# A change to a kernel

A Trainium2 kernel in Tile. Each change is traced through the code before it is run; then its result is given, and at the end why.

## The inputs

From the reference program:

~~~python
D_MODEL = 2048
BATCH = 1
SEQ = 256
DEPTH = 1
CHUNK = 64
Q_BLOCK = 128
MIX_WIDTH = D_MODEL
DIFF_HEADS = 4
DIFF_QK_DIM = 128
DIFF_V_DIM = 2 * DIFF_QK_DIM
DIFF_WIDTH = DIFF_HEADS * DIFF_V_DIM
GMLP_CHUNK = 128
GMLP_GROUPS = 8
GMLP_GROUP_DIM = 128
GMLP_WIDTH = GMLP_GROUPS * GMLP_GROUP_DIM
IN_DIM = 3 * DIFF_HEADS * 2 * DIFF_QK_DIM // 2 * 2 // 2 * 1 + 0
IN_DIM = 2 * (DIFF_HEADS * 2 * DIFF_QK_DIM) + DIFF_WIDTH + 2 * GMLP_WIDTH
NUM_BUCKETS = 32
MAX_DISTANCE = 128
FFN_HIDDEN = ((8 * D_MODEL // 3 + 255) // 256) * 256
PLE_DIM = 256
EPS = 1e-6
NEG_INF = -1e30
N_META = 16
POOL_WIDTH = D_MODEL
POOL_WINDOWS = (2, 4, 8, 16)
N_POOL_GROUPS = len(POOL_WINDOWS)
POOL_GROUP = POOL_WIDTH // N_POOL_GROUPS
CONV_WIDTH = D_MODEL
CONV_K = 3
N_BRANCHES = 2
FFN_HIDDEN_2 = ((8 * D_MODEL // 3 + 255) // 256) * 256
IN_PROJ_WIDTH = POOL_WIDTH + 3 * CONV_WIDTH + N_BRANCHES * D_MODEL
_drawn_inputs = setup_inputs
def setup_inputs(seed=0):
    out = dict(first_inputs(seed))
    for name, value in second_inputs(seed + 1).items():
        if name != "x":
            out[name + "_2"] = value
    return out
def setup_inputs(seed=0):
    import zlib
    import numpy as np
    out = dict(_drawn_inputs(seed))
    spreads = {}
    factors = {'lambda_k1': 2.957,
     'lambda_q2': 2.884,
     'gmlp_ln_b': 7.168,
     'norm_mix_g_2': 2.977,
     'b_gate_2': 8.0,
     'pool_scale_2': 30.933,
     'norm_ffn_g_2': 14.984,
     'norm_final_g_2': 7.719}
    for name, (base, spread) in spreads.items():
        noise = np.random.default_rng([zlib.crc32(name.encode()), seed]).standard_normal(out[name].shape)
        drawn = base * np.exp(spread * noise) if base else spread * noise
        out[name] = __import__('jax').numpy.asarray(drawn.astype(out[name].dtype))
    for name, factor in factors.items():
        out[name] = (out[name] * factor).astype(out[name].dtype)
    return out
~~~

## The kernel

This version passes the check below.

~~~python
import contextlib
import math
import numpy as np
import concourse.bass as bass
import concourse.tile as tile
from concourse import mybir
F32 = mybir.dt.float32
F32R = mybir.dt.float32r
I32 = mybir.dt.int32
AF = mybir.ActivationFunctionType
ALU = mybir.AluOpType
AX = mybir.AxisListType
P = 128
T = 256
D = 2048
KD = D // P
META = 16
TM = META + T
H = 4
HID = 5632
BLOCKS = (16, 16, 12)
EPS = 1e-6
NEG = -1e30
STEP = 1024
CHUNK = 2048
AHEAD = 3
RAW_BUFS = 4
COLS = {}
_n = 0
for _name, _w in (
    ("attn_g", 16), ("ffn_g", 16), ("fin_g", 16), ("mix_g2", 16), ("ffn_g2", 16),
    ("pool_s", 16), ("b_gate", 32), ("conv", 48), ("fin_g2", 16), ("subln", 2), ("lam", 4),
    ("ln_g", 8), ("ln_b", 8),
):
    COLS[_name] = (_n, _n + _w)
    _n += _w
NCOLS = _n
def plan():
    units = []
    def a(kind, w, c0, kt, k0=0, nc=256, **kw):
        units.append(dict(kind=kind, w=w, c0=c0, kt=kt, k0=k0, nc=nc, **kw))
    for j in range(2):
        a("v", "w_in", 2048 + 512 * j, 16, nc=512, j=j)
    for j in range(2):
        a("zg", "w_in", 4096 + 512 * j, 16, nc=512, j=j)
    for h in range(H):
        a("q", "w_in", 256 * h, 16, h=h)
        a("k", "w_in", 1024 + 256 * h, 16, h=h)
    for p in range(4):
        a("zu", "w_in", 3072 + 256 * p, 16, p=p)
    for p in range(8):
        a("out", "w_out", 256 * p, 16, p=p)
    t0 = 0
    for b, n in enumerate(BLOCKS):
        for p in range(n // 2):
            c = t0 * P + 256 * p
            a("w1", "ffn_w1", c, 16, p=p)
            a("w3", "ffn_w3", c, 16, p=p)
        for p in range(8):
            a("w2", "ffn_w2", 256 * p, n, k0=t0 * P, p=p, last=b == len(BLOCKS) - 1)
        t0 += n
    for p in range(8):
        a("up", "pl_w_up", 256 * p, 2, p=p)
        a("gate", "pl_w_gate", 256 * p, 16, p=p)
    for g in range(4):
        for q in range(2):
            a("u2", "w_in_2", 512 * g + 256 * q, 16, g=g, p=2 * g + q)
        for q in range(2):
            a("ga2", "w_in_2", 8192 + 512 * g + 256 * q, 16, p=2 * g + q)
        for q in range(2):
            a("pool2", "pool_w_2", 256 * q, 4, k0=512 * g, g=g, p=2 * g + q)
    for p in range(8):
        a("gc2", "w_in_2", 4096 + 256 * p, 16, p=p)
        a("v2", "w_in_2", 6144 + 256 * p, 16, p=p)
        a("gb2", "w_in_2", 2048 + 256 * p, 16, p=p)
    for p in range(8):
        a("gbr2", "w_in_2", 10240 + 256 * p, 16, p=p)
    for p in range(8):
        a("conv2", "conv_out_w_2", 256 * p, 16, p=p)
    for p in range(8):
        a("o2", "w_o_2", 256 * p, 16, p=p)
    t0 = 0
    for b, n in enumerate(BLOCKS):
        for p in range(n // 2):
            c = t0 * P + 256 * p
            a("w1b", "w_gate_up_2", c, 16, p=p)
            a("w3b", "w_gate_up_2", HID + c, 16, p=p)
        for p in range(8):
            a("w2b", "w_down_2", 256 * p, n, k0=t0 * P, p=p, last=b == len(BLOCKS) - 1)
        t0 += n
    steps = []
    for u in units:
        per = min(STEP // u["nc"], u["kt"])
        u["steps"] = u["kt"] // per
        for i in range(u["steps"]):
            steps.append(dict(u=u, i=i, kt=i * per, nk=per, size=per * u["nc"]))
    chunks = []
    for n, s in enumerate(steps):
        if n < 2 or not chunks or chunks[-1]["size"] + s["size"] > CHUNK or n == 2:
            off = chunks[-1]["off"] + P * chunks[-1]["size"] if chunks else 0
            chunks.append(dict(off=off, size=0))
        s["chunk"], s["at"] = len(chunks) - 1, chunks[-1]["size"]
        chunks[-1]["size"] += s["size"]
    return units, steps, chunks
def t5_buckets():
    rel = np.arange(-255, 128)
    n = np.abs(rel)
    edges = [8, 12, 16, 23, 32, 46, 64, 91]
    large = np.zeros_like(n) + 7
    for e in edges:
        large += n >= e
    return np.where(rel > 0, 16, 0) + np.where(n < 8, n, np.minimum(large, 15))
class Kernel:
    def __init__(self, tc, a, out):
        self.tc, self.nc, self.a, self.out = tc, tc.nc, a, out
        self.units, self.steps, self.chunks = plan()
    def col(self, name, i, n=1):
        o = COLS[name][0] + i
        return self.cols[:, o:o + n]
    def tmp(self, shape, tag, bufs=2, dt=F32):
        return self.tp.tile(shape, dt, tag=tag, name=tag, bufs=bufs)
    def misc(self):
        return self.pm.tile([P, 512], F32, tag="misc", name="misc", bufs=2)
    def rsqrt(self, m, out):
        v = self.nc.vector
        t = self.tmp([P, META], "ct", 1)[:, :m.shape[1]]
        v.tensor_scalar(t.bitcast(I32), m.bitcast(I32), 1, None, ALU.logical_shift_right)
        v.tensor_scalar(out.bitcast(I32), t.bitcast(I32), -1, 0x5F3759DF, ALU.mult, ALU.add)
        for _ in range(3):
            v.tensor_tensor(t, out, out, ALU.mult)
            v.scalar_tensor_tensor(t, t, -0.5, m, ALU.mult, ALU.mult)
            v.scalar_tensor_tensor(out, t, 1.5, out, ALU.add, ALU.mult)
    def few(self, name, n=2):
        return self.tmp([P, META], name, 2)[:, :n]
    def sums(self, parts):
        m = self.misc()
        for tt in range(2):
            for i, (x, w) in enumerate(parts):
                self.nc.tensor.matmul(m[:, 2 * tt:2 * tt + 2], x[:, tt * P:(tt + 1) * P], self.sel[:, w],
                                      start=i == 0, stop=i == len(parts) - 1)
        return m[:, 0:4].rearrange("p (t s) -> p s t", s=2)
    def root(self, m, scale):
        a, r = self.few("ca"), self.few("cr")
        self.nc.vector.tensor_scalar(a, m, scale, EPS, ALU.mult, ALU.add)
        self.rsqrt(a, r)
        return r
    def diagonal(self, r):
        d = self.tmp([P, 2, P], "dg", 2)
        for tt in range(2):
            self.nc.vector.tensor_scalar(d[:, tt], self.ident, r[:, tt:tt + 1], None, ALU.mult)
        return d
    def spread(self, d):
        m = self.misc()
        self.nc.tensor.matmul(m[:, :T].rearrange("p (a b) -> p a b", b=P), self.ones, d, start=True, stop=True)
        return m[:, :T]
    def norm_at(self, steps, parts, scale, dst):
        w = {}
        def first():
            w["m"] = self.sums(parts())
        def second():
            w["r"] = self.root(w["m"][:, 0], scale)
            w["d"] = self.diagonal(w["r"])
        def third():
            w["s"] = self.spread(w["d"])
        def fourth():
            self.nc.scalar.activation(dst, w["s"], AF.Copy)
        for n, fn in zip(steps, (first, second, third, fourth)):
            self.later(n, fn, fn is second or (fn is fourth and n > steps[2]))
        return w
    def both(self, x, w=0):
        return [(x[:, 0], w), (x[:, 1], w)]
    def square_last(self):
        sq = self.tmp([P, 2, T], "sq")
        self.nc.scalar.activation(sq, self.h[7], AF.Square)
        return sq
    def bc(self, ap, n):
        return ap.unsqueeze(1).to_broadcast([P, n, ap.shape[-1]])
    def split(self, hi, lo, src):
        self.nc.scalar.activation(hi, src, AF.Copy)
        self.nc.vector.tensor_tensor(lo, src, hi.bitcast(F32), ALU.subtract)
    def split_scaled(self, hi, lo, src, g):
        self.nc.scalar.activation(hi, src, AF.Identity, scale=g)
        self.nc.vector.scalar_tensor_tensor(lo, src, g, hi.bitcast(F32), ALU.mult, ALU.subtract)
    def xs_mv(self, kt):
        return self.xs[kt // 2][:, kt % 2]
    def gs_mv(self, kt, a=META):
        return self.gs[kt // 2][:, kt % 2, :, a:]
    def gs_x(self, p):
        return self.gs[p][:, :, :, META:]
    def split_pair(self, d, src):
        self.split(d[:, :, 0], d[:, :, 1], src)
    def load(self, c):
        ch = self.chunks[c]
        t = self.wp.tile([P, CHUNK], F32, tag="raw", name="raw", bufs=RAW_BUFS)
        n = ch["size"]
        src = self.a["w"][ch["off"]:ch["off"] + P * n].rearrange("(p l) -> p l", l=n)
        self.nc.sync.dma_start(t[:, :n], src)
        self.raw[c] = t
    def split_step(self, n):
        s = self.steps[n]
        src = self.raw[s["chunk"]][:, s["at"]:s["at"] + s["size"]]
        hi = self.wp.tile([P, STEP], F32R, tag="hi", name="hi", bufs=AHEAD + 1)[:, :s["size"]]
        lo = self.wp.tile([P, STEP], F32R, tag="lo", name="lo", bufs=AHEAD + 1)[:, :s["size"]]
        self.split(hi, lo, src)
        s["hi"] = hi.rearrange("p (k c) -> p k c", c=s["u"]["nc"])
        s["lo"] = lo.rearrange("p (k c) -> p k c", c=s["u"]["nc"])
    def acc(self):
        return self.pa.tile([P, 2, 512], F32, tag="acc", name="acc", bufs=3)
    def mm(self, n):
        s = self.steps[n]
        u = s["u"]
        if s["i"] == 0:
            u["ps"] = self.acc()
        if u is self.units[-1]:
            u.setdefault("all", []).append(s)
            return
        ps, hi, lo = u["ps"], s["hi"], s["lo"]
        kind = u["kind"]
        matmul = self.nc.tensor.matmul
        for j in range(s["nk"]):
            kt = s["kt"] + j
            first, last = kt == 0, kt == u["kt"] - 1
            if kind in ("v", "zg"):
                for tt in range(2):
                    x = self.xs_mv(kt)
                    xh, xl = (x[:, i, tt * P:(tt + 1) * P] for i in range(2))
                    matmul(ps[:, tt, :], xh, hi[:, j, :], start=first, stop=False)
                    matmul(ps[:, tt, :], xh, lo[:, j, :], start=False, stop=False)
                    matmul(ps[:, tt, :], xl, hi[:, j, :], start=False, stop=last)
                continue
            for m in range(2):
                self.mm_one(u, s, j, m)
    def mm_one(self, u, s, j, m):
        kind, ps, hi, lo = u["kind"], u["ps"], s["hi"], s["lo"]
        matmul = self.nc.tensor.matmul
        kt = s["kt"] + j
        first, last = kt == 0, kt == u["kt"] - 1
        wh = hi[:, j, m * P:(m + 1) * P]
        wl = lo[:, j, m * P:(m + 1) * P]
        if kind in ("u2", "gc2", "v2"):
            a = 0 if kind == "u2" else META - 2
            x = self.gs_mv(kt, a)
            o = ps[:, m, 0:TM - a]
            matmul(o, wh, x[:, 0, :], start=first, stop=False)
            matmul(o, wh, x[:, 1, :], start=False, stop=False)
            matmul(o, wl, x[:, 0, :], start=False, stop=last)
            return
        x = self.src[kind](u, kt)
        matmul(ps[:, m, :], wh, x, start=first, stop=False)
        matmul(ps[:, m, T:], wl, x[:, 0, :], start=False, stop=last)
    def whole(self, ps, out):
        b = self.tmp([P, 2, T], "half")
        self.nc.scalar.activation(b, ps[:, :, T:], AF.Copy)
        self.nc.vector.tensor_tensor(out, ps[:, :, :T], b, ALU.add)
    def whole_r(self, ps, out, r):
        self.whole(ps, out)
        self.nc.vector.tensor_tensor(out, out, self.bc(r, 2), ALU.mult)
    def add_residual(self, ps, p):
        h = self.h[p]
        self.nc.vector.tensor_tensor(h, ps[:, :, :T], h, ALU.add)
        self.nc.vector.tensor_tensor(h, ps[:, :, T:], h, ALU.add)
    def squares(self, p, acc):
        h = self.h[p]
        if p == 0:
            self.nc.gpsimd.tensor_tensor(acc, h, h, ALU.mult)
        else:
            sq = self.tmp([P, 2, T], "sq")
            self.nc.gpsimd.tensor_tensor(sq, h, h, ALU.mult)
            self.nc.gpsimd.tensor_tensor(acc, acc, sq, ALU.add)
    def at(self, n, fn, first=False):
        fns = self.hooks.setdefault(n, [])
        fns.insert(0 if first else len(fns), fn)
    def run(self):
        tc, nc = self.tc, self.nc
        with contextlib.ExitStack() as ctx:
            pool = lambda name, **kw: ctx.enter_context(tc.tile_pool(name=name, bufs=1, **kw))
            self.wp, self.cp, self.tp = pool("weights"), pool("const"), pool("temps")
            self.pa = pool("pacc", space=bass.MemoryType.PSUM)
            self.pm = pool("pmisc", space=bass.MemoryType.PSUM)
            ctx.enter_context(tc.manual_schedule())
            self.raw, self.hooks = {}, {}
            self.src = {}
            xs = lambda u, kt: self.xs_mv(kt)
            gs = lambda u, kt: self.gs_mv(kt)
            for k in ("q", "k", "zu", "w1", "w3", "gate", "conv2", "w1b", "w3b"):
                self.src[k] = xs
            for k in ("out", "w2", "ga2", "gb2", "gbr2", "o2", "w2b"):
                self.src[k] = gs
            self.src["up"] = lambda u, kt: self.pt[:, kt]
            self.src["pool2"] = lambda u, kt: self.xs_mv(4 * u["g"] + kt)
            self.block1 = tc.tile_pool(name="block1", bufs=1)
            self.b1 = self.block1.__enter__()
            self.prologue()
            loaded = 0
            n_steps = len(self.steps)
            for n in range(-AHEAD, n_steps):
                ahead = n + AHEAD
                if ahead < n_steps:
                    while loaded < len(self.chunks) and loaded < self.steps[ahead]["chunk"] + RAW_BUFS:
                        for fn in self.hooks.pop(("load", loaded), []):
                            fn()
                        self.load(loaded)
                        loaded += 1
                    for fn in self.hooks.pop(("split", ahead), []):
                        fn()
                    self.split_step(ahead)
                if n < 0:
                    continue
                self.n = n
                self.mm(n)
                for fn in self.hooks.pop(("mm", n), []):
                    fn()
                s = self.steps[n]
                if s["i"] == s["u"]["steps"] - 1:
                    getattr(self, "ev_" + s["u"]["kind"])(s["u"])
                for fn in self.hooks.pop(n, []):
                    fn()
            assert not self.hooks, list(self.hooks)
            self.block2.__exit__(None, None, None)
    def later(self, steps, fn, first=False):
        if steps:
            self.at(self.n + steps, fn, first)
        else:
            fn()
    def prologue(self):
        nc, a = self.nc, self.a
        cp, b1 = self.cp, self.b1
        self.cols = cp.tile([P, NCOLS], F32, name="cols")
        self.ones = cp.tile([P, P], F32, name="ones")
        self.xs = [cp.tile([P, 2, 2, T], F32R, name=f"xs{i}") for i in range(8)]
        self.gs = [cp.tile([P, 2, 2, TM], F32R, name=f"gs{i}") for i in range(8)]
        hs = [cp.tile([P, 4, T], F32, name=f"h{i}") for i in range(4)]
        self.h = [hs[i // 2][:, 2 * (i % 2):2 * (i % 2) + 2] for i in range(8)]
        self.r = cp.tile([P, TM], F32, name="r")
        self.r1 = cp.tile([P, T], F32, name="r1")
        self.acc1 = cp.tile([P, 2, T], F32, name="acc1")
        self.acc2 = cp.tile([P, 2, T], F32, name="acc2")
        self.gg = cp.tile([P, KD], F32, name="gg")
        self.gf2 = cp.tile([P, KD], F32, name="gf2")
        self.rtok = cp.tile([P, 2], F32, name="rtok")
        self.ident = cp.tile([P, P], F32, name="ident")
        self.sel = cp.tile([P, 4, 2], F32, name="sel")
        self.v = b1.tile([P, 2, 1024], F32, name="v")
        self.vn = b1.tile([P, 2, 1024], F32, name="vn")
        self.bias = b1.tile([P, H, T], F32, name="bias")
        self.wst = b1.tile([P, 8, P], F32, name="wst")
        self.bsb = b1.tile([P, 8, P], F32, name="bsb")
        self.rwb = b1.tile([P, 8, P], F32, name="rwb")
        self.subg = b1.tile([P, 2], F32, name="subg")
        self.nlam = b1.tile([P, 1], F32, name="nlam")
        nc.vector.memset(self.ones, 1.0)
        nc.vector.memset(self.sel, 1.0)
        nc.vector.memset(self.sel[:, 0, 1:2], 0.0)
        nc.vector.memset(self.sel[:, 1, 0:1], 0.0)
        nc.scalar.dma_start(self.cols, a["cols"])
        nc.scalar.activation(self.nlam, self.ones[:, 0:1], AF.Copy)
        x = a["x"].rearrange("p (k t) -> p k t", t=T)
        def load_x(p):
            nc.sync.dma_start(self.h[p], x[:, 2 * p:2 * p + 2])
        def prep_x(p):
            self.split_h(self.xs[p], p, self.col("attn_g", 2 * p, 2))
            self.squares(p, self.acc1)
        for p in range(8):
            self.at(("load", (p + 2) // 2 if p > 1 else p), lambda p=p: load_x(p))
            self.at(("split", p), lambda p=p: prep_x(p))
        def norm_x():
            w = self.norm_at((0, 1, 2, 3), lambda: self.both(self.acc1), 1.0 / D, self.r[:, META:])
            self.later(1, lambda: nc.vector.tensor_copy(self.rtok, w["r"]))
        self.at(7, lambda: self.later(1, norm_x))
        def consts1():
            nc.scalar.dma_start(self.wst, a["wst"].rearrange("p (g i) -> p g i", i=P))
            nc.scalar.dma_start(self.bsb, a["bs"].partition_broadcast(P).rearrange("p (g i) -> p g i", i=P))
        self.at(2, lambda: nc.scalar.dma_start(self.ident, a["cst"][:, 0:P]))
        self.at(8, consts1)
        self.at(12, self.consts2)
        self.at(15, self.lam)
        self.at(16, self.bias1)
        self.at(20, self.gate_rows)
        self.at(24, self.meta)
    def consts2(self):
        nc, a = self.nc, self.a
        b1 = self.b1
        self.jm = b1.tile([P, P], F32, name="jm")
        self.oh = b1.tile([P, 384], F32, tag="at", name="oh")[:32]
        self.rb = b1.tile([32, H], F32, name="rb")
        mt = b1.tile([P, 2, T], F32, tag="o", name="mt", bufs=2)
        self.mt, self.msq = (mt[:, i].rearrange("p (k t) -> p k t", t=META) for i in range(2))
        nc.scalar.dma_start(self.rb, a["rel"])
        nc.scalar.dma_start(self.oh, a["onehot"])
        nc.scalar.dma_start(self.jm, a["cst"][:, P:2 * P])
        nc.scalar.dma_start(self.mt, a["meta"].rearrange("p (k t) -> p k t", t=META))
    def lam(self):
        nc, b1 = self.nc, self.b1
        pr = b1.tile([P, 2], F32, name="lam")
        nc.vector.tensor_tensor(pr, self.col("lam", 0, 2), self.col("lam", 2, 2), ALU.mult)
        m = self.misc()
        nc.tensor.matmul(m[:, 0:2], self.ones, pr, start=True, stop=True)
        e = b1.tile([P, 2], F32, name="lame")
        nc.scalar.activation(e, m[:, 0:2], AF.Exp)
        init = 0.8 - 0.6 * math.exp(-0.0)
        nc.vector.scalar_tensor_tensor(self.nlam, e[:, 1:2], init, e[:, 0:1], ALU.subtract, ALU.subtract)
        nc.vector.tensor_scalar(self.subg, self.col("subln", 0, 2), 1.0 - init, None, ALU.mult)
        nc.vector.tensor_tensor(self.gg, self.col("fin_g", 0, KD), self.col("mix_g2", 0, KD), ALU.mult)
        nc.vector.tensor_tensor(self.gf2, self.col("fin_g", 0, KD), self.col("fin_g", 0, KD), ALU.mult)
        nc.vector.tensor_copy(self.sel[:, 2:4, 1], self.gf2[:, KD - 2:])
    def bias1(self):
        nc = self.nc
        m = self.misc()
        nc.tensor.matmul(m[:H, :384], self.rb, self.oh, start=True, stop=True)
        t = self.b1.tile([P, 384], F32, tag="att", name="tb")[:H]
        nc.scalar.activation(t, m[:H, :384], AF.Copy)
        d = self.a["scratch"]
        nc.scalar.dma_start(d, t)
        mh = self.b1.tile([P, H, T], F32, tag="qk", name="mh")
        src = bass.AP(tensor=d.tensor, offset=d.offset, ap=[[1, P], [384, H], [1, T]])
        nc.scalar.dma_start(mh, src)
        def rest():
            for i in range(2):
                m = self.misc()
                mv = m.rearrange("p (h k) -> p h k", k=T)
                nc.tensor.matmul(mv, self.jm, mh[:, 2 * i:2 * i + 2], start=True, stop=True)
                nc.scalar.activation(self.bias[:, 2 * i:2 * i + 2], mv, AF.Copy)
            nc.vector.memset(self.bias[0:64, :, 192:T], NEG)
        self.later(4, rest)
    def gate_rows(self):
        self.nc.vector.memset(self.wst[64:P, :, 0:64], 0.0)
        for i in range(2):
            m = self.misc()
            mv = m.rearrange("p (g i) -> p g i", i=P)
            self.nc.tensor.matmul(mv, self.ones, self.wst[:, 4 * i:4 * i + 4], start=True, stop=True)
            for g in range(4 * i, 4 * i + 4):
                self.nc.vector.scalar_tensor_tensor(self.rwb[:, g], mv[:, g - 4 * i], self.col("ln_b", g), self.bsb[:, g],
                                                    ALU.mult, ALU.add)
    def meta(self):
        nc = self.nc
        mt, sq = self.mt, self.msq
        nc.gpsimd.tensor_tensor(sq, mt, mt, ALU.mult)
        s = self.b1.tile([P, META], F32, name="ms")
        nc.vector.tensor_reduce(s, sq.rearrange("p k t -> p t k"), AX.X, ALU.add)
        m = self.misc()
        nc.tensor.matmul(m[:, :META], self.ones, s, start=True, stop=True)
        a = self.few("ca", META)
        nc.vector.tensor_scalar(a, m[:, :META], 1.0 / D, EPS, ALU.mult, ALU.add)
        self.rsqrt(a, self.r[:, :META])
        g = self.col("mix_g2", 0, KD)
        nc.vector.tensor_tensor(sq, mt, g.unsqueeze(2).to_broadcast([P, KD, META]), ALU.mult)
        for i in range(8):
            d = self.gs[i][:, :, :, :META]
            s = sq[:, 2 * i:2 * i + 2]
            nc.gpsimd.tensor_copy(d[:, :, 0], s)
            nc.gpsimd.tensor_tensor(d[:, :, 1], s, d[:, :, 0].bitcast(F32), ALU.subtract)
    def ev_v(self, u):
        def out():
            for tt in range(2):
                self.nc.scalar.activation(self.v[:, tt, 512 * u["j"]:512 * u["j"] + 512], u["ps"][:, tt], AF.Copy,
                                          scale=self.rtok[:, tt:tt + 1])
        if u["j"] == 0:
            self.later(3, out)
        else:
            out()
    def ev_zg(self, u):
        nc, j = self.nc, u["j"]
        if j == 0:
            self.st = [self.b1.tile([P, 2, 6], F32, name=f"st{tt}") for tt in range(2)]
        for tt in range(2):
            g = self.vn[:, tt, 512 * j:512 * j + 512]
            nc.scalar.activation(g, u["ps"][:, tt], AF.Gelu_apprx_tanh, scale=self.rtok[:, tt:tt + 1])
            nc.vector.bn_stats(self.st[tt][:, j], g)
        if j == 0:
            return
        mv = self.b1.tile([P, 2, 2], F32, name="mv")
        for tt in range(2):
            nc.vector.bn_aggr(mv[:, tt], self.st[tt].rearrange("p a b -> p (a b)"))
        r = self.root(mv[:, :, 1], 1.0)
        for tt in range(2):
            t = self.vn[:, tt]
            nc.vector.tensor_scalar(t, t, mv[:, tt, 0:1], r[:, tt:tt + 1], ALU.subtract, ALU.mult)
    def whole_pool(self, ps, out):
        self.whole(ps, out)
        self.nc.gpsimd.tensor_tensor(out, out, self.bc(self.r[:, META:], 2), ALU.mult)
    def ev_q(self, u):
        self.qk = self.b1.tile([P, 4, T], F32, tag="qk", name="qk")
        self.whole_pool(u["ps"], self.qk[:, 0:2])
    def ev_k(self, u):
        qk, h = self.qk, u["h"]
        self.whole_pool(u["ps"], qk[:, 2:4])
        self.attention(qk, h)
    def attention(self, qk, h):
        nc = self.nc
        v, s, t = nc.vector, nc.scalar, nc.tensor
        b1 = self.b1
        q, k = qk[:, 0:2], qk[:, 2:4]
        parts = ((0, P), (P, 384))
        w = {}
        def scores():
            s0 = self.misc()[:, :2 * P].rearrange("p (m k) -> p m k", k=P)
            s1 = self.misc().rearrange("p (m k) -> p m k", k=T)
            for m in range(2):
                t.matmul(s0[:, m], q[:, m, :P], k[:, m, :P], start=True, stop=True)
            for m in range(2):
                t.matmul(s1[:, m], q[:, m, P:], k[:, m], start=True, stop=True)
            w["s"] = s0, s1
        def softmax():
            lg = w["lg"] = b1.tile([P, 2, 384], F32, tag="lg", name="lg")
            mx, sm = (b1.tile([P, 4], F32, tag=g, name=g) for g in ("mx", "sm"))
            w["mx"], w["sm"] = mx, sm
            b = self.bias[:, h]
            for i, (a, e) in enumerate(parts):
                v.scalar_tensor_tensor(lg[:, :, a:e], w["s"][i], P ** -0.5, self.bc(b[:, P:] if i == 0 else b, 2),
                                       ALU.mult, ALU.add)
                v.tensor_reduce(mx[:, 2 * i:2 * i + 2], lg[:, :, a:e], AX.X, ALU.max)
            v.tensor_scalar(mx, mx, -1.0, None, ALU.mult)
        def exps():
            lg, mx, sm = w["lg"], w["mx"], w["sm"]
            for i, (a, e) in enumerate(parts):
                for m in range(2):
                    c = slice(2 * i + m, 2 * i + m + 1)
                    s.activation(lg[:, m, a:e], lg[:, m, a:e], AF.Exp, bias=mx[:, c], accum_out=sm[:, c])
        def mix():
            lg, sm = w["lg"], w["sm"]
            v.reciprocal(sm, sm)
            at = w["at"] = b1.tile([P, 384], F32, tag="at", name="at")
            for i, (a, e) in enumerate(parts):
                s0, s1 = (sm[:, 2 * i + m:2 * i + m + 1] for m in range(2))
                v.tensor_scalar(s1, s1, self.nlam, None, ALU.mult)
                v.tensor_scalar(at[:, a:e], lg[:, 0, a:e], s0, None, ALU.mult)
                v.scalar_tensor_tensor(at[:, a:e], lg[:, 1, a:e], s1, at[:, a:e], ALU.mult, ALU.add)
        def turn():
            m = w["t"] = self.misc()
            for i in range(3):
                t.transpose(m[:, i * P:(i + 1) * P], w["at"][:, i * P:(i + 1) * P], self.ident)
        def turned():
            w["att"] = b1.tile([P, 384], F32, tag="att", name="att")
            s.activation(w["att"], w["t"][:, :384], AF.Copy)
        def values():
            m = w["v"] = self.misc().rearrange("p (e t) -> p e t", t=T)
            for e in range(2):
                c = slice(256 * h + P * e, 256 * h + P * (e + 1))
                t.matmul(m[:, e], self.v[:, 0, c], w["att"][:, :T], start=True, stop=False)
                t.matmul(m[:, e, P:], self.v[:, 1, c], w["att"][:, T:], start=False, stop=True)
        def squares():
            w["o"] = b1.tile([P, 2, T], F32, tag="o", name="o", bufs=2)
            w["sq"] = self.tmp([P, 2, T], "sq")
            s.activation(w["sq"], w["v"], AF.Square)
            for e in range(2):
                s.activation(w["o"][:, e], w["v"][:, e], AF.Identity, scale=self.subg[:, e:e + 1])
            w["r"] = b1.tile([P, T], F32, tag="ro", name="ro")
            self.norm_at((3, 5, 6, 7) if h < H - 1 else (2, 3, 4, 5), lambda: self.both(w["sq"]), 0.5 / P, w["r"])
        def scale():
            nc.gpsimd.tensor_tensor(w["o"], w["o"], self.bc(w["r"], 2), ALU.mult)
        def part():
            self.split_pair(self.gs_x(h), w["o"])
        end = 2 if h < H - 1 else 0
        for n, fn in ((2, scores), (3, softmax), (4, exps), (5, mix), (6, turn), (7, turned), (8, values),
                      (9, squares), (14 + end, scale), (16 + end, part)):
            self.later(n, fn, fn in (softmax, turned, squares))
    def ev_zu(self, u):
        nc, p = self.nc, u["p"]
        v = nc.vector
        m = self.misc().rearrange("p (g t) -> p g t", t=T)
        for g in range(2):
            for tt in range(2):
                gg = 2 * p + g
                nc.tensor.matmul(m[:, g, tt * P:(tt + 1) * P], self.vn[:, tt, gg * P:(gg + 1) * P], self.wst[:, gg],
                                 start=True, stop=True)
        z = self.tmp([P, 2, T], "e1")
        self.whole_r(u["ps"], z, self.r[:, META:])
        nc.scalar.activation(z, z, AF.Gelu_apprx_tanh)
        def gate():
            st = self.tmp([P, 2, T], "e2")
            for g in range(2):
                gg = 2 * p + g
                v.scalar_tensor_tensor(st[:, g].rearrange("p (n i) -> p n i", i=P),
                                       m[:, g].rearrange("p (n i) -> p n i", i=P), self.col("ln_g", gg),
                                       self.bc(self.rwb[:, gg], 2), ALU.mult, ALU.add)
            v.tensor_tensor(z, z, st, ALU.mult)
            self.split_pair(self.gs_x(4 + p), z)
        self.later(1, gate, True)
    def ev_out(self, u):
        p = u["p"]
        self.opened(u, "ffn_g")
        if p == 7:
            self.block1.__exit__(None, None, None)
            self.block2 = self.tc.tile_pool(name="block2", bufs=1)
            self.b2 = self.block2.__enter__()
            self.pt = self.b2.tile([P, 2, 2, T], F32R, name="pt")
            self.ga = self.b2.tile([P, KD, T], F32, name="ga")
            self.gb = self.b2.tile([P, KD, T], F32, name="gb")
            self.later(20, self.load_p)
    def opened(self, u, g):
        p = u["p"]
        self.add_residual(u["ps"], p)
        if p == 7:
            sq = self.square_last()
            self.norm_at((1, 2, 3, 3), lambda: self.both(self.acc1) + self.both(sq), 1.0 / D, self.r1)
        else:
            self.squares(p, self.acc1)
        self.split_h(self.xs[p], p, self.col(g, 2 * p, 2))
    def split_h(self, d, p, g):
        for k in range(2):
            self.split_scaled(d[:, k, 0], d[:, k, 1], self.h[p][:, k], g[:, k:k + 1])
    def load_p(self):
        pf = self.b2.tile([P, 2, TM], F32, tag="u", name="pf", bufs=2)[:, :, :T]
        self.nc.scalar.dma_start(pf, self.a["p"].rearrange("p (k t) -> p k t", t=T))
        self.later(8, lambda: self.split_pair(self.pt, pf))
    def ev_w1(self, u):
        t = self.tmp([P, 2, T], "e1")
        self.whole_r(u["ps"], t, self.r1)
        self.sl = self.tmp([P, 2, T], "e2")
        self.nc.scalar.activation(self.sl, t, AF.Silu)
    def ev_w3(self, u):
        nc, sl = self.nc, self.sl
        nc.gpsimd.tensor_tensor(sl, sl, self.bc(self.r1, 2), ALU.mult)
        t = self.tmp([P, 2, T], "e1")
        self.whole(u["ps"], t)
        nc.vector.tensor_tensor(t, t, sl, ALU.mult)
        self.split_pair(self.gs_x(u["p"]), t)
    def ev_w2(self, u):
        p = u["p"]
        self.add_residual(u["ps"], p)
        if u["last"]:
            self.split_pair(self.xs[p], self.h[p])
    def ev_up(self, u):
        self.upt = self.b2.tile([P, 2, TM], F32, tag=f"w{u['p'] % 2}", name="up")[:, :, :T]
        self.whole(u["ps"], self.upt)
    def ev_gate(self, u):
        nc, p = self.nc, u["p"]
        h = self.h[p]
        t = self.tmp([P, 2, T], "e1")
        self.whole(u["ps"], t)
        nc.scalar.activation(t, t, AF.Sigmoid)
        nc.vector.tensor_tensor(t, t, self.upt, ALU.mult)
        nc.vector.tensor_tensor(h, h, t, ALU.add)
        if p == 7:
            self.norms2(self.square_last())
        self.split_h(self.gs_x(p), p, self.gg[:, 2 * p:2 * p + 2])
        if p == 7:
            return
        sq = self.acc1 if p == 0 else self.tmp([P, 2, T], "sq")
        nc.gpsimd.tensor_tensor(sq, h, h, ALU.mult)
        if p:
            nc.gpsimd.tensor_tensor(self.acc1, self.acc1, sq, ALU.add)
        def weigh():
            for k in range(2):
                c = self.gf2[:, 2 * p + k:2 * p + k + 1]
                if p == 0:
                    nc.vector.tensor_scalar(self.acc2[:, k], sq[:, k], c, None, ALU.mult)
                else:
                    nc.vector.scalar_tensor_tensor(self.acc2[:, k], sq[:, k], c, self.acc2[:, k], ALU.mult, ALU.add)
        if p:
            self.later(2, weigh)
        else:
            weigh()
    def norms2(self, sq):
        v, w = self.nc.vector, {}
        def first():
            w["m"] = self.sums(self.both(self.acc1, 0) + self.both(self.acc2, 1) + [(sq[:, 0], 2), (sq[:, 1], 3)])
        def second():
            a, r = self.few("ca", 4), self.few("cr", 4)
            v.tensor_scalar(a[:, 0:2], w["m"][:, 0], 1.0 / D, EPS, ALU.mult, ALU.add)
            v.tensor_scalar(a[:, 2:4], a[:, 0:2], EPS, None, ALU.mult)
            v.scalar_tensor_tensor(a[:, 2:4], w["m"][:, 1], 1.0 / D, a[:, 2:4], ALU.mult, ALU.add)
            self.rsqrt(a, r)
            w["d"] = [self.diagonal(r[:, 2 * i:2 * i + 2]) for i in (1, 0)]
        def third():
            for d, r in zip(w["d"], (self.r[:, META:], self.r1)):
                self.nc.scalar.activation(r, self.spread(d), AF.Copy)
        for i, fn in enumerate((first, second, third)):
            self.later(2 + i, fn)
        def residual(p):
            for k in range(2):
                h = self.h[p][:, k]
                v.scalar_tensor_tensor(h, h, self.col("fin_g", 2 * p + k), self.r1, ALU.mult, ALU.mult)
        for p in range(8):
            self.later(6 + 3 * p, lambda p=p: residual(p))
    def ev_u2(self, u):
        self.later(2 if u["p"] == 0 else 0, lambda: self.pool_sums(u))
    def pool_sums(self, u):
        nc, p, g = self.nc, u["p"], u["g"]
        s = self.b2.tile([P, 2, TM], F32, tag="u", name="u", bufs=2)
        nc.vector.tensor_tensor(s, u["ps"][:, :, :TM], self.bc(self.r, 2), ALU.mult)
        cur, lo = s, 0
        for i in range(g + 1):
            d = 1 << i
            lo += d
            new = self.b2.tile([P, 2, TM], F32, tag=f"w{i % 2}", name=f"w{i % 2}", bufs=1)
            a = META if i == g else lo
            nc.gpsimd.tensor_tensor(new[:, :, a:], cur[:, :, a:], cur[:, :, a - d:TM - d], ALU.add)
            cur = new
        def finish():
            t = self.tmp([P, 2, T], "e1")
            nc.vector.scalar_tensor_tensor(t, cur[:, :, META:], 1.0 / (1 << (g + 1)), s[:, :, META:],
                                           ALU.mult, ALU.subtract)
            self.split_pair(self.xs[p], t)
        self.later(3, finish)
    def gates(self, u, dst, c0):
        p = u["p"]
        t = self.tmp([P, 2, T], "e1")
        self.whole_r(u["ps"], t, self.r[:, META:])
        for k in range(2):
            self.nc.scalar.activation(dst[:, 2 * p + k], t[:, k], AF.Sigmoid, bias=self.col("b_gate", c0 + 2 * p + k))
    def ev_ga2(self, u):
        self.gates(u, self.ga, 0)
    def ev_gbr2(self, u):
        self.gates(u, self.gb, KD)
    def ev_pool2(self, u):
        p = u["p"]
        t = self.tmp([P, 2, T], "e1")
        self.whole(u["ps"], t)
        for k in range(2):
            g = self.ga[:, 2 * p + k]
            self.nc.vector.scalar_tensor_tensor(g, t[:, k], self.col("pool_s", 2 * p + k), g, ALU.mult, ALU.mult)
    def ev_gc2(self, u):
        self.gc = self.b2.tile([P, 2, TM], F32, tag="u", name="gc", bufs=2)[:, :, META - 2:]
        self.nc.vector.tensor_tensor(self.gc, u["ps"][:, :, :T + 2], self.bc(self.r[:, META - 2:], 2), ALU.mult)
    def ev_v2(self, u):
        nc, p, c = self.nc, u["p"], self.gc
        nc.gpsimd.tensor_tensor(c, c, self.bc(self.r[:, META - 2:], 2), ALU.mult)
        nc.vector.tensor_tensor(c, u["ps"][:, :, :T + 2], c, ALU.mult)
        y = self.y = self.tmp([P, 2, T], "e2")
        for k in range(2):
            w = [self.col("conv", 16 * i + 2 * p + k) for i in range(3)]
            nc.scalar.activation(y[:, k], c[:, k, 0:T], AF.Identity, scale=w[0])
            for i in (1, 2):
                nc.vector.scalar_tensor_tensor(y[:, k], c[:, k, i:i + T], w[i], y[:, k], ALU.mult, ALU.add)
        nc.gpsimd.tensor_tensor(y, y, self.bc(self.r[:, META:], 2), ALU.mult)
    def ev_gb2(self, u):
        t = self.tmp([P, 2, T], "e1")
        self.whole(u["ps"], t)
        self.nc.vector.tensor_tensor(t, t, self.y, ALU.mult)
        self.split_pair(self.xs[u["p"]], t)
    def ev_conv2(self, u):
        p, v = u["p"], self.nc.vector
        t = self.tmp([P, 2, T], "e1")
        self.whole(u["ps"], t)
        v.tensor_tensor(t, t, self.gb[:, 2 * p:2 * p + 2], ALU.mult)
        v.tensor_tensor(t, t, self.ga[:, 2 * p:2 * p + 2], ALU.add)
        self.split_pair(self.gs_x(p), t)
    def ev_o2(self, u):
        self.opened(u, "ffn_g2")
    ev_w1b, ev_w3b = ev_w1, ev_w3
    def ev_w2b(self, u):
        p = u["p"]
        if u is self.units[-1]:
            self.finish(u)
            return
        self.add_residual(u["ps"], p)
        if not u["last"]:
            return
        self.squares(p, self.acc1)
        if p < 7:
            self.later(2, lambda: self.scale_out(p))
    def finish(self, u):
        nc, p = self.nc, u["p"]
        h, ps = self.h[p], u["ps"]
        m = self.misc()[:, :T]
        m = [self.misc()[:, :2] for _ in range(2)]
        def total(x, **kw):
            for tt in range(2):
                nc.tensor.matmul(m[tt], x[:, tt * P:(tt + 1) * P], self.sel[:, 0], **kw)
        sq = []
        for k in range(2):
            for s in u["all"]:
                for j in range(s["nk"]):
                    self.mm_one(u, s, j, k)
            if k == 0:
                total(self.acc1[:, 0], start=True, stop=False)
                total(self.acc1[:, 1], start=False, stop=False)
            nc.vector.tensor_tensor(h[:, k], ps[:, k, :T], h[:, k], ALU.add)
            nc.vector.tensor_tensor(h[:, k], ps[:, k, T:], h[:, k], ALU.add)
            sq.append(self.tmp([P, 2, T], "sq")[:, 0])
            nc.scalar.activation(sq[k], h[:, k], AF.Square)
        for k in range(2):
            total(sq[k], start=False, stop=k == 1)
        a, r = self.few("ca"), self.few("cr")
        for tt in range(2):
            nc.vector.tensor_scalar(a[:, tt:tt + 1], m[tt][:, 0:1], 1.0 / D, EPS, ALU.mult, ALU.add)
        self.rsqrt(a, r)
        self.scale_out(p)
        m = self.spread(self.diagonal(r))
        out = self.out.rearrange("p (k t) -> p k t", t=T)
        for p in range(8):
            h = self.h[p]
            nc.vector.tensor_tensor(h, h, self.bc(m, 2), ALU.mult)
            (nc.sync if p % 2 else nc.scalar).dma_start(out[:, 2 * p:2 * p + 2], h)
    def scale_out(self, p):
        for k in range(2):
            h = self.h[p][:, k]
            self.nc.scalar.activation(h, h, AF.Identity, scale=self.col("fin_g2", 2 * p + k))
def feature_major(x):
    t, f = x.shape
    return np.ascontiguousarray(x.T.reshape(f // P, P, t).transpose(1, 0, 2)).reshape(P, -1)
def columns(*vectors):
    return np.concatenate([v.reshape(-1, P).T for v in vectors], axis=1)
def kernel(**inputs):
    import concourse.bacc as bacc
    from concourse.bass_utils import run_bass_kernel_spmd
    i = {n: np.asarray(v) for n, v in inputs.items()}
    flat = {n: i[n].reshape(-1, i[n].shape[-1]) for n in i}
    _, steps, _ = plan()
    chunks = {}
    for s in steps:
        u, k0 = s["u"], (s["u"]["k0"] + s["kt"] * P)
        w = flat[u["w"]][k0:k0 + s["nk"] * P, u["c0"]:u["c0"] + u["nc"]]
        w = w.reshape(s["nk"], P, u["nc"]).transpose(1, 0, 2).reshape(P, -1)
        chunks.setdefault(s["chunk"], []).append(w)
    w = np.concatenate([np.concatenate(chunks[c], axis=1).ravel() for c in sorted(chunks)])
    eye = np.eye(P, dtype=np.float32)
    onehot = np.zeros((32, 384), np.float32)
    buckets = t5_buckets()
    onehot[buckets, np.arange(len(buckets))] = 1.0
    arrays = {
        "w": w,
        "cols": columns(*(i[n] for n in (
            "attn_norm_g", "ffn_norm_g", "final_norm_g", "norm_mix_g_2", "norm_ffn_g_2", "pool_scale_2", "b_gate_2",
            "conv_w_2", "norm_final_g_2", "subln_g", "lambda_q1", "lambda_q2", "lambda_k1", "lambda_k2",
            "gmlp_ln_g", "gmlp_ln_b"))),
        "x": feature_major(i["x"][0]),
        "p": feature_major(i["p"][0, 0]),
        "meta": feature_major(i["meta_tokens_2"]),
        "wst": np.ascontiguousarray(i["gmlp_ws"][0].transpose(2, 0, 1)).reshape(P, -1),
        "bs": i["gmlp_b"].reshape(-1),
        "cst": np.concatenate([eye, eye[::-1]], axis=1),
        "onehot": onehot,
        "rel": i["rel_bias"],
    }
    nc = bacc.Bacc("TRN2", target_bir_lowering=False, num_devices=1, dynamic_dma_scratch_size=1024)
    args, feed = {}, {}
    for n, v in arrays.items():
        feed["in_" + n] = np.ascontiguousarray(v)
        args[n] = nc.dram_tensor("in_" + n, v.shape, mybir.dt.from_np(v.dtype), kind="ExternalInput").ap()
    out = nc.dram_tensor("out", (P, KD * T), F32, kind="ExternalOutput").ap()
    with tile.TileContext(nc) as tc:
        with tc.tile_pool(name="dram", bufs=1, space=bass.MemoryType.DRAM) as dp:
            args["scratch"] = dp.tile([H, 384], F32, name="scratch")
            Kernel(tc, args, out).run()
    r = run_bass_kernel_spmd(nc, [feed], core_ids=[0])
    o = r.results[0]["out"].reshape(P, KD, T).transpose(2, 1, 0)
    return np.ascontiguousarray(o).reshape(1, T, D)
~~~

## The check

Each version is built for the chip and then run in the instruction-level simulator with its race detector on. The run must end, and the outputs must be finite and agree with the reference within bounds. A version can fail by a data race, a semaphore race, a deadlock, NaN or inf, wrong values, a read of memory that it has not written, or a refusal by the build. The simulator fills memory that was never written with NaN and refuses most reads of bytes that still belong to an earlier tile. Tile gives a tile its slot at its first write; tiles of one tag take their slots in the order in which the code first writes them, while other ready work may be reordered; a deadlock over slots is found when the kernel is built.

## Change 1, to the kernel above

~~~diff
--- before.py
+++ after.py
@@ -39,13 +39,10 @@
     units = []
     def a(kind, w, c0, kt, k0=0, nc=256, **kw):
         units.append(dict(kind=kind, w=w, c0=c0, kt=kt, k0=k0, nc=nc, **kw))
-    for j in range(2):
-        a("v", "w_in", 2048 + 512 * j, 16, nc=512, j=j)
-    for j in range(2):
-        a("zg", "w_in", 4096 + 512 * j, 16, nc=512, j=j)
-    for h in range(H):
-        a("q", "w_in", 256 * h, 16, h=h)
-        a("k", "w_in", 1024 + 256 * h, 16, h=h)
+    for n, (kind, j) in enumerate((("v", 0), ("v", 1), ("zg", 0), ("zg", 1))):
+        a(kind, "w_in", (2048 if kind == "v" else 4096) + 512 * j, 16, nc=512, j=j)
+        a("q", "w_in", 256 * n, 16, h=n)
+        a("k", "w_in", 1024 + 256 * n, 16, h=n)
     for p in range(4):
         a("zu", "w_in", 3072 + 256 * p, 16, p=p)
     for p in range(8):
@@ -54,7 +51,7 @@
     for b, n in enumerate(BLOCKS):
         for p in range(n // 2):
             c = t0 * P + 256 * p
-            a("w1", "ffn_w1", c, 16, p=p)
+            a("w1", "ffn_w1", c, 16, p=p, last=False)
             a("w3", "ffn_w3", c, 16, p=p)
         for p in range(8):
             a("w2", "ffn_w2", 256 * p, n, k0=t0 * P, p=p, last=b == len(BLOCKS) - 1)
@@ -83,7 +80,7 @@
     for b, n in enumerate(BLOCKS):
         for p in range(n // 2):
             c = t0 * P + 256 * p
-            a("w1b", "w_gate_up_2", c, 16, p=p)
+            a("w1b", "w_gate_up_2", c, 16, p=p, last=b == len(BLOCKS) - 1 and p == n // 2 - 1)
             a("w3b", "w_gate_up_2", HID + c, 16, p=p)
         for p in range(8):
             a("w2b", "w_down_2", 256 * p, n, k0=t0 * P, p=p, last=b == len(BLOCKS) - 1)
@@ -123,13 +120,21 @@
         return self.pm.tile([P, 512], F32, tag="misc", name="misc", bufs=2)
     def rsqrt(self, m, out):
         v = self.nc.vector
-        t = self.tmp([P, META], "ct", 1)[:, :m.shape[1]]
+        t = self.few("ct", m.shape[1])
         v.tensor_scalar(t.bitcast(I32), m.bitcast(I32), 1, None, ALU.logical_shift_right)
         v.tensor_scalar(out.bitcast(I32), t.bitcast(I32), -1, 0x5F3759DF, ALU.mult, ALU.add)
         for _ in range(3):
             v.tensor_tensor(t, out, out, ALU.mult)
             v.scalar_tensor_tensor(t, t, -0.5, m, ALU.mult, ALU.mult)
             v.scalar_tensor_tensor(out, t, 1.5, out, ALU.add, ALU.mult)
+    def rsqrt_table(self, m, out):
+        v = self.nc.vector
+        t = self.few("ct")
+        self.nc.scalar.activation(out, m, AF.Sqrt)
+        v.reciprocal(out, out)
+        v.tensor_tensor(t, out, out, ALU.mult)
+        v.scalar_tensor_tensor(t, t, -0.5, m, ALU.mult, ALU.mult)
+        v.scalar_tensor_tensor(out, t, 1.5, out, ALU.add, ALU.mult)
     def few(self, name, n=2):
         return self.tmp([P, META], name, 2)[:, :n]
     def sums(self, parts):
@@ -364,19 +369,19 @@
             self.at(("load", (p + 2) // 2 if p > 1 else p), lambda p=p: load_x(p))
             self.at(("split", p), lambda p=p: prep_x(p))
         def norm_x():
-            w = self.norm_at((0, 1, 2, 3), lambda: self.both(self.acc1), 1.0 / D, self.r[:, META:])
+            w = self.norm_at((0, 1, 2, 2), lambda: self.both(self.acc1), 1.0 / D, self.r[:, META:])
             self.later(1, lambda: nc.vector.tensor_copy(self.rtok, w["r"]))
         self.at(7, lambda: self.later(1, norm_x))
         def consts1():
             nc.scalar.dma_start(self.wst, a["wst"].rearrange("p (g i) -> p g i", i=P))
             nc.scalar.dma_start(self.bsb, a["bs"].partition_broadcast(P).rearrange("p (g i) -> p g i", i=P))
         self.at(2, lambda: nc.scalar.dma_start(self.ident, a["cst"][:, 0:P]))
-        self.at(8, consts1)
-        self.at(12, self.consts2)
-        self.at(15, self.lam)
-        self.at(16, self.bias1)
-        self.at(20, self.gate_rows)
-        self.at(24, self.meta)
+        self.at(4, self.consts2)
+        self.at(9, self.bias1)
+        self.at(12, self.lam)
+        self.at(20, consts1)
+        self.at(30, self.meta)
+        self.at(34, self.gate_rows)
     def consts2(self):
         nc, a = self.nc, self.a
         b1 = self.b1
@@ -411,7 +416,7 @@
         nc.scalar.activation(t, m[:H, :384], AF.Copy)
         d = self.a["scratch"]
         nc.scalar.dma_start(d, t)
-        mh = self.b1.tile([P, H, T], F32, tag="qk", name="mh")
+        mh = self.vn[:, 0].rearrange("p (h k) -> p h k", k=T)
         src = bass.AP(tensor=d.tensor, offset=d.offset, ap=[[1, P], [384, H], [1, T]])
         nc.scalar.dma_start(mh, src)
         def rest():
@@ -545,37 +550,39 @@
             for e in range(2):
                 s.activation(w["o"][:, e], w["v"][:, e], AF.Identity, scale=self.subg[:, e:e + 1])
             w["r"] = b1.tile([P, T], F32, tag="ro", name="ro")
-            self.norm_at((3, 5, 6, 7) if h < H - 1 else (2, 3, 4, 5), lambda: self.both(w["sq"]), 0.5 / P, w["r"])
+            self.norm_at((2, 3, 4, 5), lambda: self.both(w["sq"]), 0.5 / P, w["r"])
         def scale():
             nc.gpsimd.tensor_tensor(w["o"], w["o"], self.bc(w["r"], 2), ALU.mult)
         def part():
             self.split_pair(self.gs_x(h), w["o"])
-        end = 2 if h < H - 1 else 0
-        for n, fn in ((2, scores), (3, softmax), (4, exps), (5, mix), (6, turn), (7, turned), (8, values),
-                      (9, squares), (14 + end, scale), (16 + end, part)):
+        for n, fn in ((2, scores), (3, softmax), (4, exps), (5, mix), (6, turn), (7, turned), (9, values),
+                      (10, squares), (15, scale), (16, part)):
             self.later(n, fn, fn in (softmax, turned, squares))
     def ev_zu(self, u):
         nc, p = self.nc, u["p"]
         v = nc.vector
-        m = self.misc().rearrange("p (g t) -> p g t", t=T)
-        for g in range(2):
-            for tt in range(2):
-                gg = 2 * p + g
-                nc.tensor.matmul(m[:, g, tt * P:(tt + 1) * P], self.vn[:, tt, gg * P:(gg + 1) * P], self.wst[:, gg],
-                                 start=True, stop=True)
         z = self.tmp([P, 2, T], "e1")
-        self.whole_r(u["ps"], z, self.r[:, META:])
-        nc.scalar.activation(z, z, AF.Gelu_apprx_tanh)
+        self.whole_pool(u["ps"], z)
+        w = {}
+        def products():
+            nc.scalar.activation(z, z, AF.Gelu_apprx_tanh)
+            m = w["m"] = self.misc().rearrange("p (g t) -> p g t", t=T)
+            for g in range(2):
+                for tt in range(2):
+                    gg = 2 * p + g
+                    nc.tensor.matmul(m[:, g, tt * P:(tt + 1) * P], self.vn[:, tt, gg * P:(gg + 1) * P],
+                                     self.wst[:, gg], start=True, stop=True)
         def gate():
             st = self.tmp([P, 2, T], "e2")
             for g in range(2):
                 gg = 2 * p + g
                 v.scalar_tensor_tensor(st[:, g].rearrange("p (n i) -> p n i", i=P),
-                                       m[:, g].rearrange("p (n i) -> p n i", i=P), self.col("ln_g", gg),
+                                       w["m"][:, g].rearrange("p (n i) -> p n i", i=P), self.col("ln_g", gg),
                                        self.bc(self.rwb[:, gg], 2), ALU.mult, ALU.add)
             v.tensor_tensor(z, z, st, ALU.mult)
             self.split_pair(self.gs_x(4 + p), z)
-        self.later(1, gate, True)
+        self.later(1, products)
+        self.later(2, gate, True)
     def ev_out(self, u):
         p = u["p"]
         self.opened(u, "ffn_g")
@@ -608,6 +615,8 @@
         self.whole_r(u["ps"], t, self.r1)
         self.sl = self.tmp([P, 2, T], "e2")
         self.nc.scalar.activation(self.sl, t, AF.Silu)
+        if u["last"]:
+            self.nc.scalar.activation(self.rtok[:, 0:1], self.ones[:, 0:1], AF.Sqrt)
     def ev_w3(self, u):
         nc, sl = self.nc, self.sl
         nc.gpsimd.tensor_tensor(sl, sl, self.bc(self.r1, 2), ALU.mult)
@@ -775,7 +784,7 @@
         a, r = self.few("ca"), self.few("cr")
         for tt in range(2):
             nc.vector.tensor_scalar(a[:, tt:tt + 1], m[tt][:, 0:1], 1.0 / D, EPS, ALU.mult, ALU.add)
-        self.rsqrt(a, r)
+        self.rsqrt_table(a, r)
         self.scale_out(p)
         m = self.spread(self.diagonal(r))
         out = self.out.rearrange("p (k t) -> p k t", t=T)
~~~

### Trace

1. The hunks, in order.
 - `plan()`: the first twelve units are reordered to v0,q0,k0, v1,q1,k1, zg0,q2,k2, zg1,q3,k3.
 - `w1` and `w1b` units gain `last`.
 - `rsqrt`: tag `ct` goes from one to two bufs, through `few`.
 - New `rsqrt_table`: Sqrt on ScalarE, reciprocal and one Newton step on VectorE, tag `ct`.
 - Prologue: `norm_x` steps become (0,1,2,2); the hooks of consts2, bias1, lam, consts1, meta and gate_rows move.
 - `bias1`: `mh` becomes a view of `vn[:, 0]` instead of a tile of tag `qk`.
 - `attention`: values/squares move to 9/10, norm steps become (2,3,4,5), scale/part 15/16 for all heads.
 - `ev_zu`: whole_pool on GpSimd, products one step later, gate two steps later.
 - `ev_w1`: a Sqrt write into `rtok[:, 0:1]` on the last unit.
 - `finish`: calls `rsqrt_table`.

2. Step numbers. A v or zg unit has 1024/512=2 k-tiles a step, so 8 steps; q, k and zu have 4 a step, so 4 steps. v0 is 0-7, q0 8-11, k0 12-15, v1 16-23, q1 24-27, k1 28-31, zg0 32-39, q2 40-43, k2 44-47, zg1 48-55, q3 56-59, k3 60-63, zu0..3 64-79, out0 80-83. Every step here still has size 1024, and the host packs `w` from the same `plan()`, so weight order and chunks agree.

3. Does `norm_x` write `rtok` and `r` before their first reads? It runs at hook 8: sums at 8; `second` goes first into hooks[9], giving [second, bias1, rtok copy]. hooks[10] is [v0 `out`, third, fourth]; fourth is not inserted first since 2>2 is false, so it follows `spread`. `out` reads `rtok` from step 9. `r[:, META:]` is first read by `ev_q` at 11, after fourth at 10. Ident came by DMA at hook 2. `acc1` is complete at split 7, issued at n=4. Closed.

4. Constants. consts2 at 4 loads rb, oh, jm, mt; bias1 at 9 reads rb and oh; `rest` at 13 reads jm and `mh`, and writes `bias`. Head 0's softmax is at 15+3=18. lam at 12 writes nlam (mix reads at 20) and subg (squares reads at 25). consts1 at 20 loads wst and bsb; gate_rows at 34 uses them; zu0's products are at 68. meta at 30 writes the META columns of `gs` and `r`, first needed in block 2. Each producer comes first.

5. Can `mh` in `vn` clash with zg? `vn[:, 0]` is 1024 elements = 4*256, so the rearrange fits. It is read by the matmuls at 13, and zg0 first writes `vn` at 39, zg1 at 55; both halves of all 1024 columns are overwritten before zu reads them. It is one live tile, so Tile orders the overwrite after the matmul reads. No stale bias reaches the gate.

6. Single-buffer tags. `qk`: q0 written 11, scores read at 17, q1 at 27; scores 33, q2 at 43; scores 49, q3 at 59; scores 65. `at`: oh read at 9, mix at 20. `att`: tb at 9, then 22 to 24. `o` (two): mt from 4 to meta at 30, o0 from 25 to part at 31, o1 at 41, which takes mt's freed slot. `ro`: fourth is inserted first at 30, scale follows: [fourth, meta, scale]. lg, mx, sm live 18-20. No tile is needed after the tile that takes its slot is written.

7. Does attention read `v` before it is written? Heads 0 and 1 use columns 0-511, copied at 10, read at 24 and 40. Heads 2 and 3 use 512-1023, copied at 23, read at 56 and 72. Written in time.

8. PSUM: acc is 3x2 banks, misc 2, eight in all. v0's acc is held to 10 while q0 has the second; k0 takes the third at 12, v1 the first at 16. Misc early: sums at 8, bias1 at 9 after second has read, spread at 10, lam at 12, two at 13. At 33 scores take both; hooks[34] is [softmax, gate_rows], since softmax is inserted first, so both are read before gate_rows asks for two. At 30 fourth reads the spread before meta's misc.

9. Misc with zu against head 3 (k3 ends 63). 65 scores, 66 softmax; 68 [mix, products zu0]; 69 [gate, turn]; 70 turned; 72 [values, products zu1], two live; 73 [gate, squares] reads both. 75 sums; 76 [second, products zu2]; 77 [gate, third]; 78 [fourth, scale]; 79 part; 80 products zu3; 81 gate. Never three live, so no slot cycle appears.

10. Is `gs[7]` late? zu3's gate splits into `gs[7]` at hook 81. out0 reads k-tiles 0-3 at 80, 4-7 at 81, 8-11 at 82, 12-15 at 83; `gs[7]` is tiles 14-15, at 83. `gs[3]` is written at 79 and read at 81. The order holds by two steps.

11. `ev_zu` operands: `z` is an SBUF temp, so the GpSimd multiply touches no PSUM; the PSUM evacuation in `whole` is on ScalarE and VectorE. The Trainium skill's PSUM page bars GpSimd from PSUM, and that is respected. Gelu comes after the multiply, on the same tile. z lives 67-69 with `e1` two deep; the next z is at 71.

12. Other temps: `sq` 25-27 per head, `dg` second to third, `ca`/`cr` consumed within a step or the next. Zg1's root at 55 uses r at once. All fit two bufs.

13. `ev_w1` with `last`: both kinds carry the key. `rtok` is in `const`, its last real read is zg1 at 55; `ones` is 1.0. The write is harmless.

14. `rsqrt_table`: `a` is both columns written by VectorE, a positive mean plus EPS. r = 1/sqrt(a), then r(1.5 - 0.5 a r²), the right Newton form. The Trainium skill's ScalarE page recommends Sqrt with a VectorE reciprocal, and gives sqrt 58 ULP in [1,2); the step squares that error away.

15. Space in bytes per partition: weights 65536, const 92224, temps 18816 (ct now 128), block1 48892; 225468, plus about 230 of 32-byte rounding. Block2 at 45568 is smaller than block1. The limit is about 229376-1024=228352. About 2.5 KiB stays free, and the growth is 64 bytes.

16. Weighing: no fault was met. The riskiest new access is the late `gs[7]` write, closed by `self.later(2, gate, True)` landing at 81 before the read at 83; next is `mh` in `vn`, closed by the read at 13 before zg0 at 39. The forecast is a pass.

Verdict before the run: it passes the check (chance of passing: 92 in 100).

### Result

The version passed the check.

## Why change 1 passed

A near version deadlocked:

~~~text
DeadlockException: Deadlock detected!
Tile qk_476 (needed by I-479, InstTensorTensor from kernel.py::259) is waiting for a slot of tag 'qk' (without tag= or offset=, a tile's tag is its name) of pool 'block1' (bufs=1); all of that tag's slots are held by mh_426.
Tile raw_513 (needed by I-514, InstDMACopy from kernel.py::202) is waiting for a slot of tag 'raw' (without tag= or offset=, a tile's tag is its name) of pool 'weights' (bufs=4); all of that tag's slots are held by raw_303, raw_337, raw_381, raw_454.
If the tiles on a line above must be live at the same time, raise bufs= for their tag or give some of them another tag.
  line 842, in kernel: with tile.TileContext(nc) as tc:
~~~

From that version to this one:

~~~diff
--- before.py
+++ after.py
@@ -417,5 +417,5 @@
         d = self.a["scratch"]
         nc.scalar.dma_start(d, t)
-        mh = self.b1.tile([P, H, T], F32, tag="qk", name="mh")
+        mh = self.vn[:, 0].rearrange("p (h k) -> p h k", k=T)
         src = bass.AP(tensor=d.tensor, offset=d.offset, ap=[[1, P], [384, H], [1, T]])
         nc.scalar.dma_start(mh, src)
~~~

The place that could most easily break is `bias1`. With the q units moved up, `ev_q` of head 0 first writes its `qk` tile after step 11, while `rest`, deferred by `self.later(4, rest)` from step 9, reads `mh` only after step 13.

The near version keeps `mh` in tag `qk`, which has one slot. Its message names this: `qk_476`, needed by I-479, waits for a slot held by `mh_426`. I-479 is likely the add in `whole`, called by `whole_pool`. The reader that would free `mh_426` stands later in the code. The `raw_513` line is likely a follow-on: weight loading stalls behind the blocked instructions.

The passing version writes `mh = self.vn[:, 0].rearrange("p (h k) -> p h k", k=T)`, so `qk` is free at step 11. `vn` holds no data yet: `rest` reads it at 13, `ev_zg` overwrites it at 39 and 55, and Tile orders those writes after the reads of the same tile.

In the kernel before the change `mh` shared `qk` safely: `bias1` ran at 16, `rest` at 20, and the first `ev_q` came at 35.

The deciding rule, from the message and the stated slot rule: a tile's first write waits for a slot, so with a one-slot tag the holder's last reader must not stand behind that write, by data or through the engine orders that `manual_schedule` fixes.

The trace in hindsight. The forecast was right. Steps 5 and 6 decided it: step 5 places the read of `mh` at 13 before zg0's write at 39, and step 6 puts q0's first `qk` write at 11. The trace never joins 11 and 13 to say why `mh` had to leave `qk`.



Step 15 recounts to 225468 bytes, but its limit rests on a guess that `dynamic_dma_scratch_size=1024` is subtracted as bytes per partition. The pass settles that the space fits, and settles for the build and simulator the doubts over misc slots and `gs[7]`. A run on the chip: not run.

To carry over. When units are reordered so that a one-slot tag's next tile is first written earlier, compare that step with the last deferred read of the tile holding the slot. When a temporary is moved into another tile to avoid this, check that its last read precedes that tile's real writes.
